# A change to a kernel

A Trainium2 kernel in raw Bass. Each change is traced through the code before it is run; then its result is given, and at the end why.

## The inputs

From the reference program:

~~~python
D_MODEL = 2048
BATCH = 1
SEQ = 512
DEPTH = 1
DEC_BATCH = 8
DEC_SEQ = 1
PAST_LEN = 4096
PAGE_SIZE = 128
GROUP_WIDTH = D_MODEL // 4
SSD_WIDTH = GROUP_WIDTH
SSD_HEAD_DIM = 64
SSD_HEADS = SSD_WIDTH // SSD_HEAD_DIM
SSD_GROUPS = 2
SSD_STATE = 64
SSD_CONV = 4
SSD_CHUNK = 128
XBC_WIDTH = SSD_WIDTH + 2 * SSD_GROUPS * SSD_STATE
S5_WIDTH = GROUP_WIDTH
S5_CH = 16
S5_GROUPS = S5_WIDTH // S5_CH
S5_STATE = 64
SC_WIDTH = GROUP_WIDTH
SC_CONV = 3
POOL_WIDTH = GROUP_WIDTH
POOL_WINDOWS = (2, 4, 8, 16)
POOL_GROUP = POOL_WIDTH // len(POOL_WINDOWS)
POOL_HIST = max(POOL_WINDOWS) - 1
N_MEM = 256
XA_HEADS = 4
XA_HEAD_DIM = D_MODEL // XA_HEADS
D_FF = 4 * D_MODEL
EPS = 1e-6
IN_SPLIT_SIZES = (SSD_WIDTH, XBC_WIDTH, SSD_HEADS, S5_WIDTH, SC_WIDTH, SC_WIDTH, SC_WIDTH, POOL_WIDTH)
IN_WIDTH = sum(IN_SPLIT_SIZES)
kernel_name = 'hymba_ssd_s5_conv_pool_step'
~~~

The reference program's inputs, by name, type and shape:

~~~text
x_prompt: float32 [1, 512, 2048]
x_sample: float32 [8, 1, 2048]
mem_prompt: float32 [1, 256, 2048]
state_ssd_conv: float32 [1, 8, 3, 768]
state_ssd: float32 [1, 8, 8, 64, 64]
state_s5_re: float32 [1, 8, 32, 64]
state_s5_im: float32 [1, 8, 32, 64]
state_sconv: float32 [1, 8, 2, 512]
state_pool: float32 [1, 8, 15, 512]
cache_mem_k: float32 [1, 8, 256, 4, 512]
cache_mem_v: float32 [1, 8, 256, 4, 512]
norm_mix_g: float32 [1, 2048]
w_in: float32 [1, 2048, 3848]
ssd_conv_w: float32 [1, 4, 768]
ssd_conv_b: float32 [1, 768]
ssd_dt_bias: float32 [1, 8]
ssd_a_log: float32 [1, 8]
ssd_d: float32 [1, 8]
s5_lam_re: float32 [1, 32, 64]
s5_lam_im: float32 [1, 32, 64]
s5_log_dt: float32 [1, 32]
s5_b_re: float32 [1, 32, 64, 16]
s5_b_im: float32 [1, 32, 64, 16]
s5_c_re: float32 [1, 32, 16, 64]
s5_c_im: float32 [1, 32, 16, 64]
s5_d: float32 [1, 512]
s5_w_glu: float32 [1, 512, 512]
s5_b_glu: float32 [1, 512]
sc_conv_w: float32 [1, 3, 512]
pool_w: float32 [1, 4, 128, 128]
pool_scale: float32 [1, 512]
mix_out_g: float32 [1, 2048]
w_out: float32 [1, 2048, 2048]
norm_xa_g: float32 [1, 2048]
norm_mem_g: float32 [1, 2048]
w_q: float32 [1, 2048, 2048]
w_k: float32 [1, 2048, 2048]
w_v: float32 [1, 2048, 2048]
w_o: float32 [1, 2048, 2048]
norm_mlp_g: float32 [1, 2048]
w_up: float32 [1, 2048, 8192]
w_down: float32 [1, 8192, 2048]
final_norm_g: float32 [2048]
~~~

## The kernel

This version passes the check below. Parts that the changes do not touch are left out, as marked.

~~~python
from contextlib import ExitStack
import numpy as np
import concourse.bass as bass
from concourse import mybir
from concourse.alu_op_type import AluOpType as ALU
F32 = mybir.dt.float32
F32R = mybir.dt.float32r
ACT = mybir.ActivationFunctionType
AX = mybir.AxisListType
P = 128
D = 2048
KT = D // P
SEQ = 512
NS = 8
TOK = SEQ + NS
HALF = TOK // 2
NMEM = 256
# ... lines 18 to 25 left out
NST = 16
XAH = 4
XAD = D // XAH
SCALE = float(XAD) ** -0.5
# ... lines 30 to 33 left out
T_IN, T_KV, T_OUT, T_Q, T_O, T_MLP = 0, 15, 31, 39, 47, 55
N_CHUNK = DFF // D
T_END = T_MLP + 16 * N_CHUNK
O_IN, O_KV, O_OUT, O_Q, O_O, O_MLP = 0, 30, 38, 54, 70, 86
# ... lines 38 to 66 left out
    def __call__(self, ins, sem=None):
        sem = sem or self.own
# ... lines 69 to 71 left out
        at = self.n[k]
# ... lines 73 to 83 left out
def build(nc, io, consts_ap, outs):
# ... lines 85 to 91 left out
    R_A = R_H + KT * TOK * 4
    R_B = R_A + 2 * KT * TOK * 4
# ... lines 94 to 96 left out
    def at(name, shape, off, dt=F32):
        return nc.alloc_sbuf_tensor_at(name, shape, dt, offset=off)
    def small(name, shape, dt=F32):
        n = 4
        for s in shape[1:]:
            n *= s
        t = at(name, shape, here["at"], dt)
        here["at"] += (n + 31) // 32 * 32
        assert here["at"] <= 229344, here["at"]
        return t
    ctx = ExitStack()
    with ctx:
        def sem(name):
            return ctx.enter_context(nc.semaphore(name))
# ... lines 111 to 113 left out
        LO = KT * TOK * 4
# ... lines 115 to 118 left out
        ah = at("ah", [P, KT, TOK], R_B, F32R)
        al = at("al", [P, KT, TOK], R_B + LO, F32R)
        q = at("q", [P, KT, TOK], R_A)
        oh = at("oh", [P, KT, TOK], R_B, F32R)
        ol = at("ol", [P, KT, TOK], R_B + LO, F32R)
# ... lines 124 to 136 left out
        memh = at("memh", [P, KT, NMEM], R_B, F32R)
        meml = at("meml", [P, KT, NMEM], R_B + 16384, F32R)
# ... lines 139 to 142 left out
        sm = at("sm", [P, 24, NST], R_B + 12288)
# ... lines 144 to 183 left out
        zt = at("zt", [P, 2, TOK], BU + 21440)
        wglu = at("wglu", [P, GT, GW], BU + 25600)
        hs = at("hs", [P, 32, 64], BU + 25600)
        AT = R_A + LO
# ... lines 188 to 193 stand in the diff
        idn = small("idn", [P, P])
        ones = small("ones", [P, P])
        causal = small("causal", [P, P])
        mks = small("mks", [P, 112])
        gains = small("gains", [P, 6, KT])
        cvw = small("cvw", [P, 6, 4])
        cvb = small("cvb", [P, 6])
        scw = small("scw", [P, 4, 3])
        c4 = small("c4", [P, 4, 4])
        dtb = small("dtb", [NH, 4])
        rB = small("rB", [P, TOK])
        ssq = small("ssq", [P, TOK])
        sqt = small("sqt", [P, TOK])
        upr = at("upr", [P, TOK], here["at"])
        dtr = small("dtr", [NH, TOK])
        dwt = small("dwt", [P, KT, NH])
        dwh = small("dwh", [P, KT, NH], F32R)
        dwl = small("dwl", [P, KT, NH], F32R)
        convS = small("convS", [P, 6, 24])
        scS = small("scS", [P, 4, 16])
        plS = small("plS", [P, 4, NS])
        h0 = small("h0", [P, 2, NST, NS])
        scn = small("scn", [P, 4, 10])
        s5o = small("s5o", [P, 2, NST, NS + 1])
        rmem = small("rmem", [P, 8])
        s5p = small("s5p", [P, 8, NST])
        smx = small("smx", [P, 16])
# ... lines 221 to 227 stand in the diff
        s = Signals()
        s.cst_in = sem("cst_in")
        s.gain_in = sem("gain_in")
        s.par_in = sem("par_in")
# ... lines 232 to 244 left out
        s.pe_unit = sem("pe_unit")
# ... lines 246 to 323 left out
        s.oh_hi = sem("oh_hi")
        s.oh_lo = sem("oh_lo")
# ... lines 326 to 348 left out
        s.p_exp = sem("p_exp")
# ... lines 350 to 354 left out
        s.qb = sem("qb")
        s.ss_ev = sem("ss_ev")
# ... lines 357 to 360 left out
        s.sp_tr = sem("sp_tr")
        s.sp_ask = sem("sp_ask")
        s.sp_exp = sem("sp_exp")
        s.sp_ev = sem("sp_ev")
# ... lines 365 to 370 stand in the diff
        s.hid_lo = sem("hid_lo")
        s.f_ev = sem("f_ev")
        s.f_tr = sem("f_tr")
        s.f_nat = sem("f_nat")
# ... lines 375 to 391 left out
        def lin_tile(b):
            return lin[:, 2 * b:2 * b + 2, 0:HALF]
# ... lines 394 to 399 left out
        def _(sp):
# ... lines 401 to 403 left out
            def load(T, slot, src, shape):
                if not (isinstance(T, int) and T == 0 and slot < 2):
                    sp.wait_ge(s.w_hi, 4 * T + (slot - 1))
                    sp.wait_ge(s.w_lo, 4 * T + (slot - 1))
                dst = raw[:, slot % 2, :].rearrange("p (k n) -> p k n", n=shape)
                sp.dma_start(dst, src).then_inc(raw_rdy[slot % 2], 16)
            def load_pair(T, w, col, k0=0, turned=0):
                for slot in range(4):
                    load(T, slot, kp(w)[:, bass.ds(k0 + 8 * ((slot + turned) % 2), 8), bass.ds(col + P * (slot // 2), P)], P)
            load_pair(0, io["w_in"], C_U5)
            for i in range(2):
                sp.dma_start(mnat[:, i, :], io["mem"][P * i:P * i + P, :]).then_inc(s.mem_in, 16)
            with sp.Fori(1, 10) as p:
                load_pair(p, io["w_in"], 256 * p + C_U5)
            with sp.Fori(0, 5) as p:
                load_pair(p + 10, io["w_in"], 256 * p)
            for m, w in enumerate(("w_v", "w_k")):
                with sp.Fori(0, 4) as b:
                    for u in range(8):
                        load(2 * b + (T_KV + 8 * m + u // 4), u % 4,
                             kp(io[w])[:, 2 * u:2 * u + 2, bass.ds(512 * b, 512)], 512)
            for p in range(8):
                load_pair(p + T_OUT, io["w_out"], 256 * p, 0, 1)
            def load_piece(hd, i):
                n = 16 * hd + i
                kv, b = i // NS, i % NS
                if n >= 4:
                    j = n - 4
                    if (j % 16) < NS:
                        sp.wait_ge(s.ss_ev, NS * (j // 16) + j % 16 + 1)
                    else:
                        sp.wait_ge(s.spv, NS * (j // 16) + j % 16 - NS + 1)
                else:
                    sp.wait_ge(s.split_lo, 32 + 16)
                src = io["cache_k" if kv == 0 else "cache_v"][b].rearrange("(m p) n -> p m n", p=P)
                sp.dma_start(piece[:, n % 4, :, :], src[:, :, XAD * hd:XAD * hd + XAD]).then_inc(pc_in[n % 4], 16)
# ... lines 440 to 455 stand in the diff
                with sp.Fori(0, 8) as p:
                    load_pair(16 * c + p + T_MLP, io["w_up"], 2048 * c + 256 * p)
                with sp.Fori(0, 8) as p:
                    load_pair(16 * c + p + (T_MLP + 8), io["w_down"], 256 * p, 16 * c)
            sp.wait_ge(s.out_st, 16 * N_OUT)
        @block.gpsimd
        def _(pool):
            step = Steps(pool, s.pool_own)
            def lo_unit(T, slot):
                pool.wait_ge(s.w_hi, 4 * T + slot + 1)
                pool.tensor_tensor(wlo[:, slot, :], raw[:, slot % 2, :], whi[:, slot, :].bitcast(F32),
                                   ALU.subtract).then_inc(s.w_lo, 1)
            def lo_turn(T):
                for slot in range(4):
                    lo_unit(T, slot)
            def table(st):
# ... lines 472 to 478 left out
                hc, hs = (ehi[:, i, st, :].unsqueeze(2).to_broadcast([P, 16, 32]) for i in range(2))
                lc, ls = (elo[:, i, st, :].unsqueeze(1).to_broadcast([P, 16, 32]) for i in range(2))
                step(pool.tensor_tensor(c, hc, lc, ALU.mult))
                step(pool.tensor_tensor(t, hs, ls, ALU.mult))
                step(pool.tensor_tensor(c, c, t, ALU.subtract))
# ... lines 484 to 486 left out
            for T in range(2):
                lo_turn(T)
# ... lines 489 to 493 left out
                    table(S5_AT.index(n - 2) + 2)
            with pool.Fori(T_KV, T_END) as T:
                lo_turn(T)
        @block.scalar
# ... lines 498 to 506 stand in the diff
            def hi_turn(T):
                for slot in range(4):
                    act.wait_ge(raw_rdy[slot % 2], 32 * T + 16 * (slot // 2 + 1))
                    if not (isinstance(T, int) and T == 0):
                        act.wait_ge(s.pe_unit, 4 * T + (slot - 3))
                    act.activation(whi[:, slot, :], raw[:, slot % 2, :], ACT.Copy).then_inc(s.w_hi, 1)
            def dma(out, in_, sm):
                act.dma_start(out, in_).then_inc(sm, 16)
            dma(idn[:], consts_ap[:, 0:128], s.cst_in)
# ... lines 516 to 528 left out
            for hh in range(2):
                dma(c4[64 * hh:64 * hh + 64, 0, :],
                    io["ssd_d"].rearrange("(a i h) -> a h i", a=1, h=2)[:, hh, :].to_broadcast([64, 4]), s.par_in)
# ... lines 532 to 536 left out
            for hh in range(2):
                dma(s5p[64 * hh:64 * hh + 64, 5, :],
                    io["s5_log_dt"].rearrange("(a i h) -> a h i", a=1, h=2)[:, hh, :].to_broadcast([64, NST]), s.par_in)
            def split_tile(n, k, src, g):
                act.activation(mov[n // KT][:, k, :], src, ACT.Copy, scale=gains[:, g, k:k + 1]).then_inc(s.split_hi, 1)
# ... lines 542 to 546 left out
            for k in range(KT):
                act.wait_ge(s.x_ev, k + 1)
                split_tile(k, k, xT[:, k, :], 0)
                if k == 7:
                    hi_turn(0)
# ... lines 552 to 557 left out
            act.activation(dwh[:], dwt[:], ACT.Copy).then_inc(s.dt_hi, 1)
# ... lines 559 to 572 left out
            hi_turn(1)
            act.wait_ge(s.s5_ask, 1)
            act.activation(s5p[:, 5, :], s5p[:, 5, :], ACT.Exp).then_inc(s.s5_act, 1)
            act.wait_ge(s.s5_ask, 2)
            act.activation(s5p[:, 0, :], sm[:, 0, :], ACT.Exp).then_inc(s.s5_act, 1)
            act.wait_ge(s.s5_ask, 3)
            act.activation(ang[:, 1, :, :], ang[:, 0, :, :], ACT.Sin).then_inc(s.s5_act, 1)
            act.activation(ang[:, 2, :, :], ang[:, 0, :, :], ACT.Sin, scale=0.5).then_inc(s.s5_act, 1)
# ... lines 581 to 586 left out
            for k in range(KT):
                act.wait_ge(s.mem_tr, k + 1)
                act.activation(memh[:, k, :], aux[:, k % 2, 0:NMEM], ACT.Copy,
                               scale=gains[:, 3, k:k + 1]).then_inc(s.mem_hi, 1)
            hi_turn(2)
            def store_u(T):
                for t in (2 * T, 2 * T + 1):
# ... lines 594 to 642 left out
            act.activation(dtw[:, 1, :], dtw[:, 1, :], ACT.Exp).then_inc(s.dt_act, 1)
            act.activation(dtb[:, 2:3], dtb[:, 1:2], ACT.Exp).then_inc(s.dt_act, 1)
# ... lines 645 to 651 left out
            act.activation(sdt[:, 0:8], sdt[:, 0:8], ACT.Exp).then_inc(s.dt_act, 1)
# ... lines 653 to 673 left out
            for j in range(4):
# ... lines 675 to 677 left out
                act.activation(gm[:, j % 2, :], aux[:, 2 + j % 2, :], ACT.Exp).then_inc(s.ea_act, 1)
                if j >= 1:
                    hi_units(17 + j, 18 + j)
            hi_units(21, 23)
            kv_store(1)
            for i in (2, 3):
                act.wait_ge(s.mx_pool, i - 1)
                load_pool(i)
                hi_units(19 + 2 * i, 21 + 2 * i)
            hi_units(27, 30)
# ... lines 688 to 696 left out
            hi_units(30, 31)
            norm_squares(0, s.glu_y, 1)
            hi_units(31, 33)
            root(1)
            hi_units(33, 34)
            norm_squares(1, s.sc_done, 4)
            hi_units(34, 36)
            root(2)
            kv_store(3)
            hi_units(36, 47)
            norm_squares(2, s.pl_ev, 4)
            hi_units(47, 48)
            root(3)
            kv_store(4)
            hi_units(48, 49)
# ... lines 712 to 722 left out
            for hd in range(NH):
                act.wait_ge(s.g_pre, hd + 1)
                act.activation(gm[:, hd % 2, :], gm[:, hd % 2, :], ACT.Exp).then_inc(s.g_exp, 1)
# ... lines 726 to 732 left out
                hi_units(49 + 2 * hd, 51 + 2 * hd)
# ... lines 734 to 736 left out
            def mix_hi(k):
                act.activation(mixh[:, k, :], y[:, k, :], ACT.Copy).then_inc(s.split_hi, 1)
            for k in OUT_ORDER[0:4]:
                mix_hi(k)
            hi_units(65, 67)
# ... lines 742 to 744 left out
            hi_units(67, 68)
# ... lines 746 to 757 left out
            def residual_pair(m, n, t, mo, g):
                for i in range(2):
# ... lines 760 to 762 left out
                    act.activation(flat(mo)[:, bass.ds(TOK * (m + i), TOK)], src, ACT.Copy,
                                   scale=gains[:, g, bass.ds(m + i, 1)]).then_inc(s.split_hi, 1)
                    act.activation(sqt[:], src, ACT.Square).then_inc(s.sq_done, 1)
            with act.Fori(0, 8) as p:
                hi_turn(p + (T_OUT + 1))
# ... lines 768 to 773 stand in the diff
                        dma(outs["p_ssd_conv"][i:i + 1, :],
                            uscr[C_XBC:C_XBC + 768, SEQ - 3 + i:SEQ - 2 + i].rearrange("f a -> a f"), s.out_st)
                    for b in range(NS):
                        dma(outs["s_ssd_conv"][3 * b + 2:3 * b + 3, :],
                            uscr[C_XBC:C_XBC + 768, SEQ + b:SEQ + b + 1].rearrange("f a -> a f"), s.out_st)
                        dma(outs["s_ssd_conv"][3 * b:3 * b + 2, :], io["state_ssd_conv"][3 * b + 1:3 * b + 3, :], s.out_st)
                elif part == 1:
                    for b in range(NS):
                        dma(outs["s_pool"][PH * b + PH - 1:PH * b + PH, :],
                            uscr[C_POOL:C_POOL + GW, SEQ + b:SEQ + b + 1].rearrange("f a -> a f"), s.out_st)
                        dma(outs["s_pool"][PH * b:PH * b + PH - 1, :], io["state_pool"][PH * b + 1:PH * b + PH, :], s.out_st)
                    for i in range(PH):
                        dma(outs["p_pool"][i:i + 1, :],
                            uscr[C_POOL:C_POOL + GW, SEQ - PH + i:SEQ - PH + i + 1].rearrange("f a -> a f"), s.out_st)
                elif part == 2:
                    for i, n in enumerate(("s5_re", "s5_im")):
                        for hh in range(2):
                            for j in range(NS + 1):
                                dst = outs["p_" + n][:, :] if j == NS else outs["s_" + n][32 * j:32 * j + 32, :]
                                dma(dst.rearrange("(i h) n -> h n i", h=2)[hh], s5o[64 * hh:64 * hh + 64, i, :, j], s.out_st)
                else:
                    for j in range(10):
                        dst = outs["p_sconv"][j:j + 1, :] if j < 2 else outs["s_sconv"][2 * j - 3:2 * j - 2, :]
                        dma(dst.rearrange("a (k p) -> p k a", p=P), scn[:, :, j:j + 1], s.out_st)
# ... lines 798 to 805 stand in the diff
                for k_or_v, (dst, got) in enumerate(((kNh, s.kh_in), (vNh, s.vh_in))):
                    src = outs["p_mem_v" if k_or_v else "p_mem_k"].rearrange("(m p) n -> p m n", p=P)
                    if hd == 0 and k_or_v == 0:
# ... lines 809 to 827 stand in the diff
            root(6)
            def up_pair(c, p):
                hi_turn(16 * c + p + (T_MLP + 1))
                for i in range(2):
                    act.wait_ge(s.tile_free, 32 * c + 2 * p + (O_MLP + i + 1))
                    step(act.activation(hsq[:], upr[:], ACT.Square), s.up_sq)
                    act.activation(fh[:, bass.ds(2 * p + i, 1), :], hsq[:], ACT.Copy).then_inc(s.hid_hi, 1)
            with act.Fori(0, N_CHUNK - 1) as c:
# ... lines 836 to 840 left out
                with act.Fori(0, 8) as p:
                    hi_turn(16 * c + p + (T_MLP + 9))
# ... lines 843 to 853 left out
            with act.Fori(0, 7) as p:
                hi_turn(p + (T_MLP + L + 9))
# ... lines 856 to 858 left out
            for k in range(KT):
                act.wait_ge(s.f_tr, k + 1)
                step(act.activation(ynat[:, 0:4, P * k:P * k + P],
                                    aux[:, 2 * (k % 2), :].rearrange("p (t n) -> p t n", t=4), ACT.Copy), s.f_nat)
                step(act.activation(ynat[0:NS, 4, P * k:P * k + P], aux[0:NS, 2 * (k % 2) + 1, 0:P], ACT.Copy), s.f_nat)
                if k % 4 == 3:
                    c0 = P * (k - 3)
                    dma(outs["y_prompt"].rearrange("(t p) n -> p t n", p=P)[:, :, c0:c0 + 512],
                        ynat[:, 0:4, c0:c0 + 512], s.out_st)
                    dma(outs["y_sample"][:, c0:c0 + 512], ynat[0:NS, 4, c0:c0 + 512], s.out_st)
        @block.tensor
        def _(pe):
            step = Steps(pe, s.pe_own)
            def out_unit(T, i, half, t, hi, lo, ready, order):
                if half == 0 and not (isinstance(t, int) and t < 2):
                    pe.wait_ge(s.tile_free, t - 1)
                slot = 2 * i + half
                pe.wait_ge(s.w_lo, 4 * T + slot + 1)
                for n in range(8 * half, 8 * half + 8):
                    k = order[n]
                    if ready is not None and i == 0:
                        pe.wait_ge(ready[0], ready[1] + (n + 1))
                    wh = whi[:, slot, P * (k % 8):P * (k % 8) + P]
                    wl = wlo[:, slot, P * (k % 8):P * (k % 8) + P]
                    for part, (w, m) in enumerate(((wh, hi), (wh, lo), (wl, hi))):
                        for f in range(2):
                            mm = pe.matmul(lin[:, 2 * i + f, 0:HALF], w, m[:, k, HALF * f:HALF * f + HALF],
                                           start=(n == 0 and part == 0), stop=(n == KT - 1 and part == 2))
                mm.then_inc(s.pe_unit, 1)
            def out_tile(T, i, t, hi, lo, ready, order=range(KT)):
                for half in range(2):
                    out_unit(T, i, half, t, hi, lo, ready, order)
            def pair(T, t, hi, lo, ready=None, order=range(KT)):
                out_tile(T, 0, t, hi, lo, ready, order)
                out_tile(T, 1, t + 1, hi, lo, ready, order)
# ... lines 894 to 902 left out
            for k in range(KT):
# ... lines 904 to 906 left out
                for i in range(4):
                    pe.transpose(aux[:, b, P * i:P * i + P], xnat[:, i, P * k:P * k + P], idn[:])
                pe.transpose(aux[:, b + 1, 0:NS], xnat[0:NS, 4, P * k:P * k + P], idn[0:NS, 0:NS]).then_inc(s.x_tr, 1)
# ... lines 910 to 920 left out
            pair(1, 2, xh, xl)
            pe.wait_ge(s.st_in, 80)
            pe.wait_ge(s.dt_ev, 1)
            for i in range(6):
                pe.transpose(aux[:, 0, 24 * i:24 * i + 24], cvnat[:, P * i:P * i + P], idn[0:24, 0:24])
            for i in range(4):
                pe.transpose(aux[:, 0, 144 + 16 * i:160 + 16 * i], scnat[:, P * i:P * i + P], idn[0:16, 0:16])
# ... lines 928 to 930 left out
            for c in range(2):
                for st in range(NST):
                    mm = pe.transpose(aux[:, 1, 128 * c + 8 * st:128 * c + 8 * st + 8],
                                      s5nat[:, c, P * st:P * st + P], idn[0:NS, 0:NS])
# ... lines 935 to 938 left out
            for c in range(2):
                for f in range(4):
                    pe.transpose(aux[:, 2 + c, P * f:P * f + P], bexp[:, c, 4 * f:4 * f + 4, :, :].rearrange("p a b c -> p (a b c)"), idn[:])
                    mm = pe.transpose(aux[:, c, P * f:P * f + P], cexp[:, c, f, :, :].rearrange("p a b -> p (a b)"), idn[:])
# ... lines 943 to 945 left out
            for k in range(KT):
                if k >= 2:
                    pe.wait_ge(s.mem_lo, k - 1)
                for i in range(2):
                    mm = pe.transpose(aux[:, k % 2, P * i:P * i + P], mnat[:, i, P * k:P * k + P], idn[:])
# ... lines 951 to 972 left out
            def kv_units(first, last):
                for g in range(first, last):
# ... lines 975 to 977 left out
                    slot = u % 4
                    pe.wait_ge(s.w_lo, 4 * T_KV + g + 1)
                    for j in range(2):
                        kk = 2 * u + j
                        wh, wl = whi[:, slot, 512 * j:512 * j + 512], wlo[:, slot, 512 * j:512 * j + 512]
                        for m in range(2):
                            for n, (a, w) in enumerate(((memh, wh), (meml, wh), (memh, wl))):
                                mm = pe.matmul(lin[:, 2 * (b % 2) + m, :], a[:, kk, P * m:P * m + P], w,
                                               start=(kk == 0 and n == 0), stop=(kk == KT - 1 and n == 2))
# ... lines 987 to 992 stand in the diff
                else:
                    pe.wait_ge(s.so_ev, hd)
                for d in range(4):
                    for m in range(2):
# ... lines 997 to 1002 stand in the diff
                    n = 4 * hd + tt
                    pe.wait_ge(s.p_ev, n + 1)
                    if n >= 1:
                        pe.wait_ge(s.pt_ev, n)
# ... lines 1007 to 1023 stand in the diff
                    k = 4 * hd + d
                    if d < 2:
                        pe.wait_ge(s.ss_ev, 8 * hd + 8)
                    else:
                        pe.wait_ge(s.o_ev, k - 1)
                    for m in range(2):
# ... lines 1030 to 1064 stand in the diff
                    if st > 0:
                        s5_out(st - 1)
                        if st % 4 == 0:
                            pe.wait_ge(s.s5_y, st // 4)
                    s5_in(st)
                out_unit(2 + n // 4, n // 2 % 2, n % 2, 4 + n // 2, xh, xl, None, range(KT))
# ... lines 1071 to 1087 left out
            for c in range(NC):
                for j, row in enumerate((2, 5, 3)):
                    mm = pe.transpose(aux[:, 0, 32 * c + 8 * j:32 * c + 8 * j + 8],
                                      dtw[:, row, CH * c:CH * c + CH], idn[0:NH, 0:NH])
            mm.then_inc(s.tm_tr, 1)
            pe.wait_ge(s.cv_act, 6)
            for c in range(NC):
                mm = pe.transpose(aux[:, 1, P * c:P * c + P], xc[:, 4, CH * c:CH * c + CH], idn[:])
# ... lines 1096 to 1131 left out
            for c in range(NC):
                if c == 0:
                    pe.wait_ge(s.pl_ev, 4)
                for i in range(4):
                    mm = pe.transpose(aux[:, 0, P * i:P * i + P], xc[:, i, CH * c:CH * c + CH], idn[:])
# ... lines 1137 to 1145 left out
            def running_sums(hd):
                if hd >= 2:
                    pe.wait_ge(s.g_pre, hd - 1)
                pe.matmul(aux[:, hd % 2, :], idn[0:NH, hd:hd + 1].to_broadcast([NH, P]), dtw[:, 3, 0:SEQ],
# ... lines 1150 to 1171 left out
            for i in range(4):
                mm = pe.transpose(aux[:, 0, P * i:P * i + P], hst[:, NC, P * i:P * i + P], idn[:])
# ... lines 1174 to 1177 left out
            pair(T_OUT, O_OUT, mixh, mixl, (s.split_lo, KT), OUT_ORDER)
            with pe.Fori(1, 8) as p:
                pair(p + T_OUT, 2 * p + O_OUT, mixh, mixl, None, OUT_ORDER)
            out_tile(T_Q, 0, O_Q, ah, al, (s.split_lo, 2 * KT))
            statistics(5, 3 * KT, 2)
            out_tile(T_Q, 1, O_Q + 1, ah, al, None)
# ... lines 1184 to 1192 stand in the diff
            out_tile(T_MLP, 0, O_MLP, mh, ml, (s.split_lo, 3 * KT))
            statistics(6, 4 * KT, 2)
            out_tile(T_MLP, 1, O_MLP + 1, mh, ml, None)
            with pe.Fori(1, 8) as p:
                pair(p + T_MLP, 2 * p + O_MLP, mh, ml)
            with pe.Fori(0, 8) as p:
                pair(p + (T_MLP + 8), 2 * p + (O_MLP + 16), fh, fl, (s.hid_lo, 0))
            with pe.Fori(1, N_CHUNK) as c:
                with pe.Fori(0, 8) as p:
                    pair(16 * c + p + T_MLP, 32 * c + 2 * p + O_MLP, mh, ml)
                with pe.Fori(0, 8) as p:
                    pair(16 * c + p + (T_MLP + 8), 32 * c + 2 * p + (O_MLP + 16), fh, fl, (s.hid_lo, 16 * c))
            statistics(7, 5 * KT, 2)
            for k in range(KT):
# ... lines 1207 to 1210 left out
                for i in range(4):
                    pe.transpose(aux[:, b, P * i:P * i + P], h[:, k, P * i:P * i + P], idn[:])
                pe.transpose(aux[0:NS, b + 1, 0:P], h[:, k, SEQ:TOK], idn[:]).then_inc(s.f_tr, 1)
        @block.vector
        def _(v):
            step = Steps(v, s.dve_own)
            def tt(out, a, b, op, sm=None):
                step(v.tensor_tensor(out, a, b, op), sm)
            def ts(out, a, s1, s2=None, op0=ALU.mult, op1=None, sm=None):
                if op1 is None:
                    step(v.tensor_scalar(out, a, s1, None, op0), sm)
                else:
                    step(v.tensor_scalar(out, a, s1, s2, op0, op1), sm)
            def stt(out, a, sc, b, op0, op1, sm=None):
                step(v.scalar_tensor_tensor(out=out, in0=a, scalar=sc, in1=b, op0=op0, op1=op1), sm)
            def cp(out, a, sm=None):
                step(v.tensor_copy(out, a), sm)
            def add_square(n, first):
                v.wait_ge(s.sq_done, n + 1)
                if first:
                    cp(ssq[:], sqt[:], s.ss_done)
                else:
                    tt(ssq[:], ssq[:], sqt[:], ALU.add, s.ss_done)
            def inverse(n, width, bank):
                v.wait_ge(s.stat_mm, n + 1)
                ts(halves(rB[:]), aux[:, bank:bank + 2, 0:HALF], 1.0 / width, EPS, ALU.mult, ALU.add)
                step(v.reciprocal(rB[:], rB[:]), s.inv_done)
            v.wait_ge(s.gain_in, 16 * 6)
            for k in range(KT + 1):
                if k < KT:
                    v.wait_ge(s.x_tr, k + 1)
                    cp(xT[:, k, 0:SEQ], aux[:, 2 * (k % 2), :])
                    cp(xT[:, k, SEQ:TOK], aux[:, 2 * (k % 2) + 1, 0:NS], s.x_ev)
                if k >= 1:
                    v.wait_ge(s.split_hi, k)
                    stt(xl[:, k - 1, :], xT[:, k - 1, :], gains[:, 0, k - 1:k], xh[:, k - 1, :].bitcast(F32),
                        ALU.mult, ALU.subtract, s.split_lo)
# ... lines 1248 to 1250 left out
            tt(dwl[:], dwt[:], dwh[:].bitcast(F32), ALU.subtract, s.dt_lo)
            v.wait_ge(s.r_ready, 1)
            def evict_u(t):
                v.wait_ge(s.pe_unit, 2 * t + 2)
# ... lines 1255 to 1267 left out
            step(v.tensor_copy(sm[:, 23, :], s5p[:, 5, :]), s.s5_ask)
            v.wait_ge(s.s5_act, 1)
            tt(sm[:, 0, :], s5p[:, 3, :], s5p[:, 5, :], ALU.mult, s.s5_ask)
            tt(sm[:, 1, :], s5p[:, 4, :], s5p[:, 5, :], ALU.mult)
            for k in range(9):
                ts(ang[:, 3, k, :], sm[:, 1, :], float(2 ** k))
            a0, a3 = ang[:, 0, :, :], ang[:, 3, :, :]
            ts(a0, a3, float(1 / (2 * np.pi)), ROUND, ALU.mult, ALU.add)
            ts(a0, a0, -ROUND, None, ALU.add)
            for c in (PI2_A, PI2_B, PI2_C):
                stt(a3, a0, -c, a3, ALU.mult, ALU.add)
            ts(a0, a3, PI_IN, -PI_IN, ALU.min, ALU.max, s.s5_ask)
# ... lines 1280 to 1383 left out
            def evict_kv(b):
                v.wait_ge(s.pe_unit, 4 * (T_KV + 2 * b) + 8)
# ... lines 1386 to 1514 left out
            for c in range(NC):
# ... lines 1516 to 1524 left out
                for g in range(2):
                    r, w = slice(64 * g, 64 * g + 64), slice(256 * g, 256 * g + 256)
                    o = hst[r, c + 1, w]
                    if c > 0:
                        tt(o.rearrange("p (h n) -> p h n", h=4), hst[r, c, w].rearrange("p (h n) -> p h n", h=4),
                           decs[r, :, c:c + 1].to_broadcast([64, 4, HD]), ALU.mult)
                        tt(o, o, aux[r, 1, w], ALU.add, s.h_ev if g else None)
                    else:
                        cp(o, aux[r, 1, w], s.h_ev if g else None)
# ... lines 1534 to 1539 left out
            ts(r64[:, 0:32], r64[:, 0:32], s64[:, 1:2])
            tt(ht[:], r64[:, 0:32].unsqueeze(2).to_broadcast([P, 32, 64]), r64[:, 32:96].unsqueeze(1).to_broadcast([P, 32, 64]), ALU.mult)
            stt(hs[:].rearrange("p a b -> p (a b)"), hs[:].rearrange("p a b -> p (a b)"), s64[:, 0:1],
                ht[:].rearrange("p a b -> p (a b)"), ALU.mult, ALU.add)
            tt(ht[:], hs[:], r64[:, 96:160].unsqueeze(1).to_broadcast([P, 32, 64]), ALU.mult)
            step(v.tensor_reduce(y64[:], ht[:], AX.X, ALU.add), s.ss_y)
            def g_pre(hd):
# ... lines 1547 to 1549 left out
                for c in range(NC):
                    w = slice(CH * c, CH * c + CH)
                    ts(gm[:, hd % 2, w], aux[:, hd % 2, w], tm[:, 2, c, hd:hd + 1], 0.0, ALU.add, ALU.min,
                       s.g_pre if c == 3 else None)
            g_pre(0)
            for hd in range(NH):
# ... lines 1556 to 1562 left out
                if hd % 2 == 1:
# ... lines 1564 to 1568 left out
                    cp(zs[:, i, :], zt[:, i % 2, SEQ:TOK], s.z_use)
# ... lines 1570 to 1575 left out
            def mix_lo(n):
                k = OUT_ORDER[n]
                v.wait_ge(s.split_hi, KT + n + 1)
                tt(mixl[:, k, :], y[:, k, :], mixh[:, k, :].bitcast(F32), ALU.subtract, s.split_lo)
# ... lines 1580 to 1591 left out
            for g in range(2):
                for i in (2 * g, 2 * g + 1):
                    cp(pst[:, i, :], aux[:, 0, P * i + 64 * g:P * i + 64 * g + 64], s.ps_ev if i == 3 else None)
            v.wait_ge(s.h_in, 16)
            def residual_pair(T, m, n, lo, g):
                for i in range(2):
                    v.wait_ge(s.pe_unit, 4 * T + (2 * i + 2))
# ... lines 1599 to 1601 left out
                    if lo is not None:
                        v.wait_ge(s.split_hi, n + (i + 1))
                        stt(flat(lo[0])[:, w], ht, gains[:, g, bass.ds(m + i, 1)], flat(lo[1])[:, w].bitcast(F32),
                            ALU.mult, ALU.subtract, s.split_lo)
# ... lines 1606 to 1608 left out
            def residual(T0, n0, lo, g):
                step(v.memset(ssq[:], 0.0))
                with v.Fori(0, 8) as p:
                    step.enter(p, [(s.tile_free, 2), (s.ss_done, 2)] + ([(s.split_lo, 2)] if lo else []))
                    residual_pair(p + T0, 2 * p, 2 * p + n0, lo, g)
                    step.leave(8)
            residual(T_OUT, 2 * KT, (al, ah), 2)
            inverse(5, D, 2)
            def evict_q(t):
                v.wait_ge(s.pe_unit, 4 * T_Q + 2 * t + 2)
# ... lines 1619 to 1633 stand in the diff
                    ts(smx[:, 1:2], smx[:, 0:1], -SCALE, sm=s.p_ask)
                    for b in (2 * t4, 2 * t4 + 1):
                        m = 8 * hd + b
                        i = 16 * hd + b
                        v.wait_ge(s.qb, m + 1)
                        v.wait_ge(pc_in[i % 4], 16 * (i // 4 + 1))
                        for mt in range(2):
                            step(v.tensor_tensor_reduce(piece[:, i % 4, mt, :], piece[:, i % 4, mt, :], aux[:, b % 2, :],
                                                        1.0, 0.0, ALU.mult, ALU.add, ssc[:, mt, b:b + 1]),
                                 s.ss_ev if mt else None)
# ... lines 1644 to 1671 stand in the diff
            def up_pair(T, c, p):
                for i in range(2):
                    v.wait_ge(s.pe_unit, 4 * T + (2 * i + 2))
                    n = 16 * c + 2 * p
# ... lines 1676 to 1678 left out
                    tt(flat(fl)[:, w], hsq[:], flat(fh)[:, w].bitcast(F32), ALU.subtract, s.hid_lo)
# ... lines 1680 to 1707 left out
_IN = {
    "x_prompt": (SEQ, D), "x_sample": (NS, D), "mem_prompt": (NMEM, D), "state_ssd_conv": (24, 768),
    "state_ssd": (NS, NH, 4096), "state_s5_re": (NS, D), "state_s5_im": (NS, D), "state_sconv": (16, GW),
    "state_pool": (NS * PH, GW), "cache_mem_k": (NS, NMEM, D), "cache_mem_v": (NS, NMEM, D),
# ... lines 1712 to 1716 left out
    "w_q": (D, D), "w_k": (D, D), "w_v": (D, D), "w_o": (D, D), "norm_mlp_g": (D,), "w_up": (D, DFF),
# ... lines 1718 to 1720 left out
_OUT = [
# ... lines 1722 to 1725 left out
    ("p_mem_k", (NMEM, D), (1, 1, NMEM, XAH, XAD)), ("p_mem_v", (NMEM, D), (1, 1, NMEM, XAH, XAD)),
# ... lines 1727 to 1734 left out
    arrays, io = {}, {}
# ... lines 1736 to 1738 left out
        io[_SHORT.get(name, name)] = nc.dram_tensor("in_" + name, shape, mybir.dt.from_np(a.dtype), kind="ExternalInput").ap()
# ... lines 1740 to 1745 left out
~~~

## The check

Each version is built for the chip and then run in the instruction-level simulator with its race detector on. The run must end, and the outputs must be finite and agree with the reference within bounds. A version can fail by a data race, a semaphore race, a deadlock, NaN or inf, wrong values, a read of memory that it has not written, or a refusal by the build. The simulator fills memory that was never written with NaN and refuses most reads of bytes that still belong to an earlier tile. The race detector takes semaphore waits and drains, with what follows from them, as order. Queue order serves between TensorE's matmuls and transposes, except in the row-tile case below; on another engine it does not order a compute instruction's write after an earlier compute instruction's read, whatever the distance. It also counts as data races, when nothing orders them, two engines on one PSUM bank and 32-partition quadrant, reads included; two matmuls from different row tiles of one tiling mode into one bank and quadrant; and two Pool instructions in which different Q7 cores both read or both write the same 16 partitions, the cores being counted from each operand's start partition. A wait on an engine's compute instruction covers its earlier compute instructions. Most reads of SBUF or PSUM bytes last written under another tensor's name are refused, padding included.

## Change 1, to the kernel above

~~~diff
--- before.py
+++ after.py
@@ -188,6 +188,7 @@
         kNh = at("kNh", [P, 2, XAD], AT)
         kTh = at("kTh", [P, 4, NMEM], AT + 4096)
         vNh = at("vNh", [P, 2, XAD], AT + 8192)
+        po = at("po", [NS, XAD], AT + 4096)
         pT = at("pT", [P, 2, SEQ], AT + 12288)
         piece = at("piece", [P, 4, 2, XAD], AT + 16384)
         ynat = at("ynat", [P, 5, D], R_A)
@@ -221,7 +222,7 @@
         hsq = at("hsq", [P, TOK], here["at"])
         pr = small("pr", [P, NMEM])
         prs = small("prs", [NS, NMEM])
-        pTs = small("pTs", [P, 2, NS])
+        pTd = small("pTd", [P, 2, NS, NS])
         ssc = small("ssc", [P, 2, NS])
         lin = ctx.enter_context(nc.psum_tensor("lin", [P, 4, 512], F32))
         aux = ctx.enter_context(nc.psum_tensor("aux", [P, 4, 512], F32))
@@ -365,6 +366,8 @@
         s.sp_tb = sem("sp_tb")
         s.sp_tev = sem("sp_tev")
         s.spv = sem("spv")
+        s.po_ev = sem("po_ev")
+        s.so_tr = sem("so_tr")
         s.so_ev = sem("so_ev")
         s.up_sq = sem("up_sq")
         s.hid_hi = sem("hid_hi")
@@ -408,7 +411,9 @@
                 dst = raw[:, slot % 2, :].rearrange("p (k n) -> p k n", n=shape)
                 sp.dma_start(dst, src).then_inc(raw_rdy[slot % 2], 16)
             def load_pair(T, w, col, k0=0, turned=0):
-                for slot in range(4):
+                load_slots(T, w, col, range(4), k0, turned)
+            def load_slots(T, w, col, slots, k0=0, turned=0):
+                for slot in slots:
                     load(T, slot, kp(w)[:, bass.ds(k0 + 8 * ((slot + turned) % 2), 8), bass.ds(col + P * (slot // 2), P)], P)
             load_pair(0, io["w_in"], C_U5)
             for i in range(2):
@@ -439,17 +444,30 @@
                 sp.dma_start(piece[:, n % 4, :, :], src[:, :, XAD * hd:XAD * hd + XAD]).then_inc(pc_in[n % 4], 16)
             load_pair(T_Q, io["w_q"], 0)
             load_pair(T_Q + 1, io["w_q"], 256)
+            load_pair(T_Q + 2, io["w_q"], 512)
             for hd in range(XAH):
                 for i in range(4):
                     load_piece(hd, i)
                 if hd < XAH - 1:
-                    load_pair(T_Q + 2 * hd + 2, io["w_q"], 512 * hd + 512)
+                    T, w, c0 = T_Q + 2 * hd + 3, io["w_q"], 512 * hd + 768
+                    load_slots(T, w, c0, (0, 1))
+                    load_piece(hd, 4)
+                    load_piece(hd, 5)
+                    load_slots(T, w, c0, (2,))
+                    load_piece(hd, 6)
+                    load_piece(hd, 7)
+                    load_slots(T, w, c0, (3,))
                 else:
+                    for i in range(4, 8):
+                        load_piece(hd, i)
+                for i in range(8, 12):
+                    load_piece(hd, i)
+                if hd < XAH - 2:
+                    load_pair(T_Q + 2 * hd + 4, io["w_q"], 512 * hd + 1024)
+                elif hd == XAH - 2:
                     load_pair(T_O, io["w_o"], 0)
-                for i in range(4, 16):
+                for i in range(12, 16):
                     load_piece(hd, i)
-                if hd < XAH - 1:
-                    load_pair(T_Q + 2 * hd + 3, io["w_q"], 512 * hd + 768)
             with sp.Fori(1, 8) as p:
                 load_pair(p + T_O, io["w_o"], 256 * p)
             with sp.Fori(0, N_CHUNK) as c:
@@ -498,9 +516,9 @@
         def _(act):
             ctx.enter_context(nc.allow_non_contiguous_dma(reason="small parameters and states"))
             step = Steps(act, s.act_own)
-            def hi_units(first, last):
+            def hi_units(first, last, T0=T_KV):
                 for g in range(first, last):
-                    slot, n = g % 4, 4 * T_KV + g
+                    slot, n = g % 4, 4 * T0 + g
                     act.wait_ge(raw_rdy[slot % 2], 16 * (n // 2 + 1))
                     act.wait_ge(s.pe_unit, n - 3)
                     act.activation(whi[:, slot, :], raw[:, slot % 2, :], ACT.Copy).then_inc(s.w_hi, 1)
@@ -768,6 +786,10 @@
                 residual_pair(2 * p, 2 * p + 2 * KT, 2 * p + O_OUT, ah, 2)
             root(5)
             hi_turn(T_Q + 1)
+            hi_turn(T_Q + 2)
+            def o_hi(first, last):
+                for k in range(first, last):
+                    act.activation(oh[:, k, :], q[:, k, :], ACT.Copy).then_inc(s.oh_hi, 1)
             def store_states(part):
                 if part == 0:
                     for i in range(3):
@@ -798,8 +820,9 @@
                     for b in range(NS):
                         dma(outs["s_sconv"][2 * b:2 * b + 1, :], io["state_sconv"][2 * b + 1:2 * b + 2, :], s.out_st)
             for hd in range(XAH):
+                last = hd == XAH - 1
+                W = 8 * hd + 12
                 if hd >= 1:
-                    hi_turn(T_Q + 2 * hd + 1)
                     act.wait_ge(s.so_ev, hd)
                 if hd == 0:
                     act.wait_ge(s.tile_free, O_Q)
@@ -809,19 +832,27 @@
                         for i in range(2):
                             act.wait_ge(kv_out[i], 16 * 4)
                     dma(dst[:], src[:, :, XAD * hd:XAD * hd + XAD], got)
-                hi_turn(T_Q + 2 * hd + 2)
+                if last:
+                    act.wait_ge(s.pe_unit, 4 * T_O)
                 for tt in range(4):
                     n = 4 * hd + tt
+                    if not last:
+                        hi_units(W + tt, W + tt + 1, T_Q)
                     act.wait_ge(s.p_ask, n + 1)
-                    act.activation(pr[:], lin[:, tt, 0:NMEM], ACT.Exp, scale=SCALE,
+                    act.activation(pr[:], aux[:, 2, 0:NMEM], ACT.Exp, scale=SCALE,
                                    bias=smx[:, 1:2], accum_out=smx[:, 2:3]).then_inc(s.p_exp, 1)
+                    if last:
+                        o_hi(3 * tt, 3 * tt + 3)
+                store_states(hd)
+                if not last:
+                    hi_units(W + 4, W + 6, T_Q)
                 act.wait_ge(s.sp_ask, hd + 1)
                 act.activation(prs[:], aux[0:NS, 2, 0:NMEM], ACT.Exp, scale=SCALE, bias=smx[0:NS, 5:6],
                                accum_out=smx[0:NS, 6:7]).then_inc(s.sp_exp, 1)
-                store_states(hd)
-            for k in range(KT):
-                act.wait_ge(s.so_ev, XAH)
-                act.activation(oh[:, k, :], q[:, k, :], ACT.Copy).then_inc(s.oh_hi, 1)
+                if not last:
+                    hi_units(W + 6, W + 8, T_Q)
+            act.wait_ge(s.so_ev, XAH)
+            o_hi(12, KT)
             with act.Fori(0, 8) as p:
                 hi_turn(p + (T_O + 1))
                 residual_pair(2 * p, 2 * p + 3 * KT, 2 * p + O_O, mh, 4)
@@ -987,6 +1018,10 @@
                     mm.then_inc(s.pe_unit, 1)
             def attention(hd):
                 f0 = 4 * hd
+                def unit(w):
+                    if hd < XAH - 1:
+                        out_unit(T_Q + 2 * hd + 2 + w // 4, w // 2 % 2, w % 2, O_Q + 4 * hd + 4 + w // 2,
+                                 ah, al, None, range(KT))
                 pe.wait_ge(s.kh_in, 16 * hd + 16)
                 if hd == 0:
                     pe.wait_ge(s.inv_done, 6)
@@ -997,6 +1032,7 @@
                         mm = pe.transpose(aux[:, d // 2, NMEM * (d % 2) + P * m:NMEM * (d % 2) + P * m + P],
                                           kNh[:, m, P * d:P * d + P], idn[:])
                 mm.then_inc(s.kt_tr, 1)
+                unit(0)
                 pe.wait_ge(s.kt_ev, hd + 1)
                 pe.wait_ge(s.tile_free, O_Q + 4 * hd + 4)
                 def prob_t(tt):
@@ -1007,17 +1043,26 @@
                     for m in range(2):
                         mm = pe.transpose(aux[:, 3, P * m:P * m + P], pr[:, P * m:P * m + P], idn[:])
                     mm.then_inc(s.p_tr, 1)
+                def query_rows(b):
+                    if b >= 2:
+                        pe.wait_ge(s.ss_ev, 8 * hd + b - 1)
+                    for d in range(4):
+                        mm = pe.matmul(aux[:, b % 2, P * d:P * d + P],
+                                       q[:, f0 + d, SEQ + b:SEQ + b + 1].to_broadcast([P, P]), idn[:],
+                                       start=True, stop=True)
+                    mm.then_inc(s.qb, 1)
                 for tt in range(4):
-                    n = 4 * hd + tt
+                    if tt >= 1:
+                        pe.wait_ge(s.p_exp, 4 * hd + tt)
                     for d in range(4):
-                        mm = pe.matmul(lin[:, tt, 0:NMEM], q[:, f0 + d, P * tt:P * tt + P],
+                        mm = pe.matmul(aux[:, 2, 0:NMEM], q[:, f0 + d, P * tt:P * tt + P],
                                        kTh[:, d, :], start=(d == 0), stop=(d == 3))
                     mm.then_inc(s.sc2, 1)
-                    if tt >= 1:
-                        prob_t(tt - 1)
                     for b in (2 * tt, 2 * tt + 1):
-                        sample_query(hd, b)
-                prob_t(3)
+                        query_rows(b)
+                    unit(1 + tt)
+                    prob_t(tt)
+                unit(5)
                 pe.wait_ge(s.pt_ev, 4 * hd + 4)
                 pe.wait_ge(s.vh_in, 16 * hd + 16)
                 for d in range(4):
@@ -1030,35 +1075,29 @@
                         mm = pe.matmul(aux[:, d % 2, :], vNh[:, m, P * d:P * d + P], pT[:, m, :],
                                        start=(m == 0), stop=(m == 1))
                     mm.then_inc(s.pv, 1)
-                pe.wait_ge(s.p_exp, 4 * hd + 4)
-                for m in range(2):
-                    mm = pe.transpose(aux[0:NS, 2, P * m:P * m + P], ssc[:, m, :], idn[:])
-                mm.then_inc(s.sp_tr, 1)
+                    if d == 1:
+                        pe.wait_ge(s.p_exp, 4 * hd + 4)
+                        for m in range(2):
+                            mm = pe.transpose(aux[0:NS, 2, P * m:P * m + P], ssc[:, m, :], idn[:])
+                        mm.then_inc(s.sp_tr, 1)
+                unit(6)
                 pe.wait_ge(s.sp_ev, hd + 1)
                 for m in range(2):
                     mm = pe.transpose(aux[:, 3, 256 + 8 * m:264 + 8 * m], prs[:, P * m:P * m + P], idn[0:NS, 0:NS])
                 mm.then_inc(s.sp_tb, 1)
+                unit(7)
                 pe.wait_ge(s.sp_tev, hd + 1)
                 for b in range(NS):
                     n = 16 * hd + 8 + b
                     pe.wait_ge(pc_in[n % 4], 16 * (n // 4 + 1))
-                    for d in range(4):
-                        for m in range(2):
-                            mm = pe.matmul(aux[:, 2, 256 + 8 * d + b:257 + 8 * d + b],
-                                           piece[:, n % 4, m, P * d:P * d + P], pTs[:, m, b:b + 1],
-                                           start=(m == 0), stop=(m == 1))
+                    for m in range(2):
+                        mm = pe.matmul(aux[0:NS, 2, :], pTd[:, m, b, :], piece[:, n % 4, m, :],
+                                       start=(b == 0 and m == 0), stop=(b == NS - 1 and m == 1))
                     mm.then_inc(s.spv, 1)
-            def sample_query(hd, b):
-                n = 8 * hd + b
-                if b >= 2:
-                    pe.wait_ge(s.ss_ev, n - 1)
-                elif hd > 0 or b == 0:
-                    pass
+                pe.wait_ge(s.po_ev, hd + 1)
                 for d in range(4):
-                    mm = pe.matmul(aux[:, b % 2, P * d:P * d + P],
-                                   q[:, 4 * hd + d, SEQ + b:SEQ + b + 1].to_broadcast([P, P]), idn[:],
-                                   start=True, stop=True)
-                mm.then_inc(s.qb, 1)
+                    mm = pe.transpose(aux[:, 3, 288 + 8 * d:296 + 8 * d], po[:, P * d:P * d + P], idn[0:NS, 0:NS])
+                mm.then_inc(s.so_tr, 1)
             for n in range(52):
                 if n in S5_AT:
                     st = S5_AT.index(n)
@@ -1184,9 +1223,6 @@
             pair(T_Q + 1, O_Q + 2, ah, al)
             for hd in range(XAH):
                 attention(hd)
-                if hd < XAH - 1:
-                    for j in (2, 3):
-                        pair(T_Q + 2 * hd + j, O_Q + 4 * hd + 2 * j, ah, al)
             pair(T_O, O_O, oh, ol, (s.oh_lo, 0))
             with pe.Fori(1, 8) as p:
                 pair(p + T_O, 2 * p + O_O, oh, ol)
@@ -1619,15 +1655,21 @@
                 if t == 0:
                     v.wait_ge(s.r_ready, 6)
                 tt(halves(q[:, t, :]), lin_tile(t % 2), halves(rB[:]), ALU.mult, s.tile_free)
+            def o_lo(first, last):
+                for k in range(first, last):
+                    v.wait_ge(s.oh_hi, k + 1)
+                    tt(ol[:, k, :], q[:, k, :], oh[:, k, :].bitcast(F32), ALU.subtract, s.oh_lo)
+            step(v.memset(pTd[:].rearrange("p m a b -> p (m a b)"), 0.0))
+            for t in range(4):
+                evict_q(t)
             for hd in range(XAH):
-                for t in range(4 * hd, 4 * hd + 4):
-                    evict_q(t)
+                last = hd == XAH - 1
                 v.wait_ge(s.kt_tr, hd + 1)
                 cp(kTh[:].rearrange("p (a d) m -> p a (d m)", a=2), aux[:, 0:2, :], s.kt_ev)
                 for t4 in range(4):
                     n = 4 * hd + t4
                     v.wait_ge(s.sc2, n + 1)
-                    sc = lin[:, t4, 0:NMEM]
+                    sc = aux[:, 2, 0:NMEM]
                     step(v.tensor_reduce(smx[:, 0:1], sc, AX.X, ALU.max))
                     if n >= 1:
                         v.wait_ge(s.p_tr, n)
@@ -1644,28 +1686,40 @@
                     v.wait_ge(s.p_exp, n + 1)
                     step(v.reciprocal(smx[:, 3:4], smx[:, 2:3]))
                     ts(pr[:], pr[:], smx[:, 3:4], sm=s.p_ev)
+                    if last and t4 >= 1:
+                        o_lo(3 * t4 - 3, 3 * t4)
                     v.wait_ge(s.p_tr, n + 1)
                     if n >= 4:
                         v.wait_ge(s.pv, 4 * hd)
                     cp(pT[:, :, P * t4:P * t4 + P], aux[:, 3, 0:NMEM].rearrange("p (m t) -> p m t", m=2), s.pt_ev)
+                    if not last and t4 in (0, 2):
+                        evict_q(4 * hd + 4 + t4 // 2)
+                if last:
+                    o_lo(9, 12)
+                else:
+                    evict_q(4 * hd + 6)
                 for d in range(4):
                     k = 4 * hd + d
                     v.wait_ge(s.pv, k + 1)
                     cp(q[:, k, 0:SEQ], aux[:, d % 2, :], s.o_ev)
-                v.wait_ge(s.sp_tr, hd + 1)
-                sc = aux[0:NS, 2, 0:NMEM]
-                step(v.tensor_reduce(smx[0:NS, 4:5], sc, AX.X, ALU.max))
-                ts(smx[0:NS, 5:6], smx[0:NS, 4:5], -SCALE, sm=s.sp_ask)
+                    if d == 1:
+                        v.wait_ge(s.sp_tr, hd + 1)
+                        sc = aux[0:NS, 2, 0:NMEM]
+                        step(v.tensor_reduce(smx[0:NS, 4:5], sc, AX.X, ALU.max))
+                        ts(smx[0:NS, 5:6], smx[0:NS, 4:5], -SCALE, sm=s.sp_ask)
                 v.wait_ge(s.sp_exp, hd + 1)
                 step(v.reciprocal(smx[0:NS, 7:8], smx[0:NS, 6:7]))
                 ts(prs[:], prs[:], smx[0:NS, 7:8], sm=s.sp_ev)
                 v.wait_ge(s.sp_tb, hd + 1)
-                cp(pTs[:].rearrange("p a b -> p (a b)"), aux[:, 3, 256:272], s.sp_tev)
+                cp(pTd[:].rearrange("p m a b -> p m (a b)")[:, :, 0:NS * NS:NS + 1],
+                   aux[:, 3, 256:272].rearrange("p (m b) -> p m b", m=2), s.sp_tev)
+                if not last:
+                    evict_q(4 * hd + 7)
                 v.wait_ge(s.spv, 8 * hd + 8)
-                cp(q[:, 4 * hd:4 * hd + 4, SEQ:TOK], aux[:, 2, 256:288].rearrange("p (d b) -> p d b", d=4), s.so_ev)
-            for k in range(KT):
-                v.wait_ge(s.oh_hi, k + 1)
-                tt(ol[:, k, :], q[:, k, :], oh[:, k, :].bitcast(F32), ALU.subtract, s.oh_lo)
+                cp(po[:], aux[0:NS, 2, :], s.po_ev)
+                v.wait_ge(s.so_tr, hd + 1)
+                cp(q[:, 4 * hd:4 * hd + 4, SEQ:TOK], aux[:, 3, 288:320].rearrange("p (d b) -> p d b", d=4), s.so_ev)
+            o_lo(12, KT)
             residual(T_O, 3 * KT, (ml, mh), 4)
             inverse(6, D, 2)
             v.wait_ge(s.r_ready, 7)
~~~

### Trace

1. Hunks in order.
 - `po` [8,512] goes at AT+4096. `pTs` (64 B) becomes `pTd` [P,2,8,8] (512 B). Semaphores `po_ev` and `so_tr` are added.
 - SP: `load_slots`; T_Q+2 loads early, and later w_q pairs and T_O interleave with `piece` loads.
 - ACT: `hi_units` takes T0; `hi_turn(T_Q+2)`; `o_hi`; prompt exp reads aux bank 2; `store_states` moves.
 - PE: `unit(w)` interleaved in attention (lin); scores in aux 2; sample output as [8,512] in aux 2, turned through aux 3 at 288:320; the pairs after attention go.
 - DVE: memset of `pTd`, `evict_q` spread out, `o_lo` split, diagonal copy, `po` copy.

2. Space. `pTd` adds 448 B. Printed smalls through `smx` sum to 16416 (NH = 8). Then pr 1024 + prs 1024 + pTd 512 + ssc 64 = 2624, giving 19040. R_A, R_B and lower regions take 33280 + 66560 + 66560 = 166400 if R_H is 0. Staging of raw 8192, whi 16384 and wlo 16384 gives 207360. The sum is 226400 against 229344. The base lines are left out, so this is an estimate, with 2944 B spare. `hsq` (2080 B) covers pr, prs and 32 B of `pTd`, but it is used in the MLP, after the last `pTd` read.

3. Turn numbering, relative to 4*T_Q. ACT: T_Q comes from the last trip of `hi_turn(p + (T_OUT + 1))`, then g4..11, then W=12: 12..19, W=20: 20..27, W=28: 28..35, where 32..35 is T_O. The last head does none, and the loop resumes at T_O+1. PE: g0..7, then 8..15, 16..23, 24..31, then T_O. SP: T_Q+2; hd 0: +3, +4; hd 1: +5, +6; hd 2: +7, T_O. Columns are 768, 1024, up to 1792 = 7*256. All agree.

4. Does the ring deadlock at hd 0?
 - ACT g12 needs `pe_unit` 9, given by unit(0) before the scores. Its raw load needs w_hi 11, done by `hi_turn(T_Q+2)`.
 - ACT g13 needs 10 = unit(1), which PE issues before `prob_t(0)`.
 - SP slot 2 (g14) waits for w_hi 13, after pieces 4 and 5, which need `ss_ev` 1 and 2. DVE gives those at t4=0 without needing `p_exp`.
 - Slot 3 (g15) follows pieces 6 and 7 (`ss_ev` 3, 4, from t4=1). ACT needs g15 only at tt=3, with `pe_unit` 12 = unit(3), issued at tt=2.
 - Pieces 6 and 7 are needed at t4=3, and nothing before them on SP needs tt=3. No cycle here.

5. Later in the head. Pieces 8..11 need `ss_ev` 5..8. T_Q+4 slot 2 needs w_hi 17 (g16, `pe_unit` 13 = unit(4)). Slot 3 needs w_hi 18 (g17, `pe_unit` 14 = unit(5)). Both are hi_units(W+4, W+6), placed before the `sp_ask` wait, so SP reaches piece 12 (`spv` 1) without sample exp. g18 and g19 need units 6 and 7: unit(6) precedes the `sp_ev` wait, and unit(7) follows `sp_tb`, which ACT has already enabled. Head 1 repeats with g20 needing unit(0) of hd 1 and w_hi 19; g19 is done. For hd 2 the T_O slots follow the same pattern. For hd 3 SP loads only pieces.

6. DVE evictions against PE. evict_q(4) waits for 4*T_Q+10 = unit(1), before `prob_t(0)`, whose p_tr DVE has already awaited. evict_q(5) needs unit(3), before `prob_t(2)`. evict_q(6) needs unit(5), issued before the PE wait on `pt_ev`. evict_q(7) needs unit(7), after `sp_tb` and before the `sp_tev` wait; DVE gives `sp_tev` first. PE side: unit(4), t=60, needs tile_free 59 (tile 4 out); unit(6), t=61, needs 60 (tile 5 out); the next head needs 62, met by evict_q(7). T_O's first tile needs 69 of 70. lin pairs match, i = w//2%2 with t%2.

7. Do PE and a reader meet in aux bank 2? Scores at tt>=1 wait for `p_exp` 4*hd+tt, and DVE's max read precedes `p_ask`. At tt=0 of a later head, PE has waited for `po_ev` and `so_ev`; at hd 0 it waits for `inv_done` 6. `sp_tr` transposes wait for `p_exp` 4*hd+4. Sample matmuls wait for `sp_tev`, which follows `sp_exp`. `cp(po[:], ...)` waits for spv 8*hd+8, and PE next writes after `po_ev`. Ordered throughout, which matters because the Trainium skill's PSUM page makes same bank and quadrant accesses by two engines an error.

8. Bank 3: `prob_t` waits for pt_ev n. `sp_tb` follows pt_ev 4*hd+4, and so_tr transposes follow `sp_tev`. The next head's `prob_t(0)` waits for a p_ev that DVE issues after its so_ev copy. Banks 0 and 1: query rows b<2 follow `kt_ev`, b>=2 follow ss_ev 8*hd+b-1; pv d<2 waits for ss_ev 8*hd+8, and d>=2 for o_ev k-1. DVE's new wait on `sp_tr` after d=1 is met because PE issues it right after pv d=1, before waiting for o_ev again.

9. Sample output values. The slice `0:NS * NS:NS + 1` hits 0, 9, ..., 63, so `pTd[:, m, b, :]` holds only column b. The matmul adds row b to output partition b and zero to the others. `start` is only at b=0, m=0, and no other group enters bank 2 in between. By the skill's PSUM page, a first_mm clears bits over the bank, and here that happens once per group. Output is 512 fp32, one bank; stationary is [128,8], moving [128,512]. Off-diagonal zeros come from the memset, stepped before the first `sp_tev`. Rewriting the diagonal follows the earlier spv wait.

10. `po` over `kTh`: PE score reads precede spv, which DVE awaits. PE's `po` transposes are awaited by so_tr before the next full `kTh` write. All of `po` is written before it is read, and all of `kTh` is rewritten per head, so no foreign-name read occurs. The transposes use idn[0:NS, 0:NS] and land in 288:320, d-major, matching the rearranged copy into `q`.

11. `oh`/`ol` over `ah`/`al`: the last head may still have units reading `ah`? `act.wait_ge(s.pe_unit, 4 * T_O)` covers every w_q unit, and DVE's `ol` writes follow `oh_hi`, hence that wait. k 0..11 belong to heads 0..2, final at so_ev 3, which ACT awaited; 12..15 follow so_ev 4. o_lo at t4=1 needs oh_hi 3, issued after exp 0; o_lo(9,12) needs the set after exp 3. No cycle.

12. `pr`: DVE waits for p_tr n before `p_ask`, so ACT's overwrite follows PE's read. `prs`: ACT waited for so_ev. `whi` slots: the n-3 wait covers PE, and PE waited for w_lo, which covers Pool. `piece` slots are refilled after ss_ev or spv of n-4. The moved `store_states` reads states finished long before attention; two left-out lines there cannot be checked.

13. No fault is found. The riskiest access is the single bank 2 shared by scores, sample scores and sample output, closed by `pe.wait_ge(s.p_exp, 4 * hd + tt)` and `pe.wait_ge(s.po_ev, hd + 1)`. The residual risk is the space total and unseen lines. The forecast is a pass.

Verdict before the run: it passes the check (chance of passing: 88 in 100).

### Result

The version passed the check.

## Why change 1 passed

A near version deadlocked:

~~~text
DeadlockException: Deadlock detected!
simulate(): machine quiescent with 43 timeline(s) still parked — deadlock:
  core 0 I-1277: parked on SemWait { wait: SyncWait { sync_type: semaphore, id: 114, ant_name: Some("w_hi"), wait_mode: sem_ge_reg, wait_value: None, wait_reg: Some("Pool_tmp_1274") }, receive_overhead_ns: 35 }
  core 0 I-14099: parked on SemWait { wait: SyncWait { sync_type: semaphore, id: 220, ant_name: Some("p_exp"), wait_mode: sem_ge_imm, wait_value: Some(1), wait_reg: None }, receive_overhead_ns: 7 }
[cut]
~~~

From that version to this one:

~~~diff
--- before.py
+++ after.py
@@ -412,5 +412,7 @@
                 sp.dma_start(dst, src).then_inc(raw_rdy[slot % 2], 16)
             def load_pair(T, w, col, k0=0, turned=0):
-                for slot in range(4):
+                load_slots(T, w, col, range(4), k0, turned)
+            def load_slots(T, w, col, slots, k0=0, turned=0):
+                for slot in slots:
                     load(T, slot, kp(w)[:, bass.ds(k0 + 8 * ((slot + turned) % 2), 8), bass.ds(col + P * (slot // 2), P)], P)
             load_pair(0, io["w_in"], C_U5)
@@ -443,14 +445,27 @@
             load_pair(T_Q, io["w_q"], 0)
             load_pair(T_Q + 1, io["w_q"], 256)
+            load_pair(T_Q + 2, io["w_q"], 512)
             for hd in range(XAH):
-                w, c0 = (io["w_q"], 512 * hd + 512) if hd < XAH - 1 else (io["w_o"], 0)
                 for i in range(4):
                     load_piece(hd, i)
-                load_pair(T_Q + 2 * hd + 2, w, c0)
-                for i in range(4, 8):
+                if hd < XAH - 1:
+                    T, w, c0 = T_Q + 2 * hd + 3, io["w_q"], 512 * hd + 768
+                    load_slots(T, w, c0, (0, 1))
+                    load_piece(hd, 4)
+                    load_piece(hd, 5)
+                    load_slots(T, w, c0, (2,))
+                    load_piece(hd, 6)
+                    load_piece(hd, 7)
+                    load_slots(T, w, c0, (3,))
+                else:
+                    for i in range(4, 8):
+                        load_piece(hd, i)
+                for i in range(8, 12):
                     load_piece(hd, i)
-                if hd < XAH - 1:
-                    load_pair(T_Q + 2 * hd + 3, w, c0 + 256)
-                for i in range(8, 16):
+                if hd < XAH - 2:
+                    load_pair(T_Q + 2 * hd + 4, io["w_q"], 512 * hd + 1024)
+                elif hd == XAH - 2:
+                    load_pair(T_O, io["w_o"], 0)
+                for i in range(12, 16):
                     load_piece(hd, i)
             with sp.Fori(1, 8) as p:
~~~

The weak place is head 0, before the first prompt exp. ACT runs `hi_units(W + tt, W + tt + 1, T_Q)`, so it needs slot 0 of turn T_Q+3 loaded before it can raise `p_exp` to 1.

In the passing version `load_slots(T, w, c0, (0, 1))` stands before `load_piece(hd, 4)`. `load_pair(T_Q + 2, io["w_q"], 512)` already stands before the pieces. The load of T_Q+3 slot 0 therefore waits only for earlier conversions and, through pieces 0 to 3, for `split_lo` 48.

The near version put `load_pair(T_Q + 2 * hd + 3, w, c0 + 256)` after pieces 4 to 7. Pieces 4 and 5 need `ss_ev` 1 and 2, which DVE gives at t4=0. Piece 6 needs `ss_ev` 3, which DVE gives at t4=1, after `v.wait_ge(s.p_exp, n + 1)` with n=0. ACT holds that exp behind the load that SP has queued after piece 6, which closes the cycle.

The message fits: one timeline is parked on `p_exp` at 1, and Pool is parked on `w_hi`, likely for the same missing conversion. It does not name the whole cycle.

The rule comes from the code: each queue runs its waits in order. Loading slot 0 before pieces 4 to 7 also lets `ss_ev` 3 and 4 arrive before slot 3 is needed at tt=3.

The trace in hindsight. The forecast was right. Step 4 decided it: g12 needs `pe_unit` 9 and raw data whose load needs `w_hi` 11, and neither needs `p_exp`. Slot 3 follows pieces 6 and 7 but is first needed at tt=3. Recounting the ring, eviction and space numbers confirms steps 2 to 6. One remark is false: step 12 speaks of two left-out lines in `store_states`, but the whole function is printed in the kernel. Step 13 ranked the sharing of bank 2 as riskiest, while the near run shows the SP load order was the tighter place; step 4 had closed it. Step 2's total assumed a base of 0 for R_H. The result settles that doubt for the build. The chip was not run.

To carry over. When weight loads and data-piece loads share one in-order queue, check for each load that the waits queued ahead of it do not depend on the step that first needs it. Do this slot by slot for the first head.
